# A change to a kernel

A Trainium2 kernel in Tile. Each change is traced through the code before it is run; then its result is given, and at the end why.

## The inputs

From the reference program:

~~~python
D_MODEL = 1024
BATCH = 1
SEQ = 256
DEPTH = 2
HEAD_DIM = 64
ROT_DIM = HEAD_DIM // 4
ROPE_THETA = 500000.0
NORM_EPS = 1e-6
NEG_INF = -1e30
MOBA_HEADS = 8
MOBA_BLOCK = 256
MOBA_TOPK = 3
MOBA_Q_CHUNK = 32
NSA_HEADS = 8
NSA_KV_HEADS = 2
NSA_GROUP = NSA_HEADS // NSA_KV_HEADS
NSA_CMP_LEN = 32
NSA_CMP_STRIDE = 16
NSA_CMP_HIDDEN = 256
NSA_SEL_BLOCK = 64
NSA_SEL_TOPK = 16
NSA_WINDOW = 512
NSA_Q_CHUNK = 32
NSA_FORCE = 1e4
DIFF_HEADS = 8
DIFF_QK_DIM = HEAD_DIM
DIFF_V_DIM = 2 * HEAD_DIM
DIFF_Q_CHUNK = 128
FFN_HIDDEN = -(-8 * D_MODEL // (3 * 256)) * 256
MOBA_W = MOBA_HEADS * HEAD_DIM
NSA_Q_W = NSA_HEADS * HEAD_DIM
NSA_KV_W = 3 * 2 * NSA_KV_HEADS * HEAD_DIM
NSA_GATE_W = 3 * NSA_HEADS
SPARSE_IN = 3 * MOBA_W + NSA_Q_W + NSA_KV_W + NSA_GATE_W
SPARSE_SPLITS = [MOBA_W, 2 * MOBA_W, 3 * MOBA_W, 3 * MOBA_W + NSA_Q_W, 3 * MOBA_W + NSA_Q_W + NSA_KV_W]
SPARSE_OUT = MOBA_W + NSA_Q_W
DIFF_OUT = DIFF_HEADS * DIFF_V_DIM
~~~

The reference program's inputs, by name, type and shape:

~~~text
x: float32 [1, 256, 1024]
c: float32 [1, 1024]
positions: int32 [1, 256]
ada_w: float32 [2, 1024, 6144]
ada_b: float32 [2, 6144]
attn_norm: float32 [2, 1024]
ffn_norm: float32 [2, 1024]
ffn_w_gate: float32 [2, 1024, 2816]
ffn_w_up: float32 [2, 1024, 2816]
ffn_w_down: float32 [2, 2816, 1024]
sp_w_in: float32 [1, 1024, 2840]
sp_w_out: float32 [1, 1024, 1024]
moba_q_norm: float32 [1, 64]
moba_k_norm: float32 [1, 64]
nsa_q_norm: float32 [1, 64]
nsa_k_norm: float32 [1, 3, 64]
nsa_cmp_pos: float32 [1, 2, 32, 64]
nsa_cmp_w1: float32 [1, 2, 32, 64, 256]
nsa_cmp_w2: float32 [1, 2, 256, 64]
diff_w_in: float32 [1, 1024, 3072]
diff_w_out: float32 [1, 1024, 1024]
diff_q_norm: float32 [1, 64]
diff_k_norm: float32 [1, 64]
diff_lambda: float32 [1, 4, 64]
diff_out_norm: float32 [1, 128]
~~~

## The kernel

This version passes the check below. Parts that the changes do not touch are left out, as marked.

~~~python
import math
from contextlib import ExitStack
import numpy as np
import concourse.bass as bass
import concourse.tile as tile
from concourse import bass_isa, mybir
from concourse._compat import with_exitstack
F32 = mybir.dt.float32
F32R = mybir.dt.float32r
I32 = mybir.dt.int32
AF = mybir.ActivationFunctionType
ALU = mybir.AluOpType
AX = mybir.AxisListType
P = 128
S = 256
D = 1024
FF = 2816
NT = S // P
KD = D // P
NEG = -1e30
EPS = 1e-6
RC = 0.703952253
RD = 1.68191391
RSEED = 520226633.0
TWO_PI = 2.0 * math.pi
C1 = 6.28125
C2 = float(np.float32(TWO_PI - C1))
C3 = float(np.float32(TWO_PI - C1 - C2))
RND = 12582912.0
WARM = 0
NQ = 2
def weave(*gens):
    live = [[g, n, 0] for g, n in gens]
    while live:
        live.sort(key=lambda e: (e[2] + 0.5) / e[1])
        e = live[0]
        try:
            next(e[0])
            e[2] += 1
        except StopIteration:
            live.remove(e)
def drain(g):
    for _ in g:
        pass
@with_exitstack
def tile_trunk(ctx: ExitStack, tc: tile.TileContext, x, c, positions, ada_w, ada_b, attn_norm, ffn_norm,
               ffn_w_gate, ffn_w_up, ffn_w_down, sp_w_in, sp_w_out, moba_q_norm, moba_k_norm, nsa_q_norm,
               nsa_k_norm, nsa_cmp_pos, nsa_cmp_w1, nsa_cmp_w2, diff_w_in, diff_w_out, diff_q_norm,
               diff_k_norm, diff_lambda, diff_out_norm, out):
    nc = tc.nc
    V, A, T, G = nc.vector, nc.scalar, nc.tensor, nc.gpsimd
    cp = ctx.enter_context(tc.tile_pool(name="cp", bufs=1))
    wp = ctx.enter_context(tc.tile_pool(name="wp", bufs=1))
    sp = ctx.enter_context(tc.tile_pool(name="sp", bufs=1))
    pp = ctx.enter_context(tc.tile_pool(name="pp", bufs=1, space=bass.MemoryType.PSUM))
    bank_tiles = [pp.tile([P, 512], F32, name=f"bank{i}") for i in range(8)]
    bank_at = {}
    def bank(*group):
        i = bank_at.get(group, 0)
        bank_at[group] = i + 1
        return bank_tiles[group[i % len(group)]]
    ACC, SC, TR, OT, CB = [], [], [], [], []
    PT = []
    def banks(acc, sc, tr, ot, cb=(), pt=()):
        ACC[:], SC[:], TR[:], OT[:], CB[:], PT[:] = acc, sc, tr, ot, cb, pt
    banks([0, 1, 2], [4, 5], [6, 7], [3], [3])
    FACC = (0, 1, 2, 3)
    FGU = (4, 5, 6, 7)
    uid = [0]
    def nm(s):
        uid[0] += 1
        return f"{s}{uid[0]}"
    def tmp(shape, tag, bufs, dt=F32):
        return sp.tile(shape, dt, name=nm(tag), tag=tag, bufs=bufs)
    dma = nc.sync.dma_start
    def gdma(*a):
        return tc.keep_in_program_order(nc.gpsimd.dma_start(*a))
    closed = {}
    chain = []
    def mm(o, lhsT, rhs, start, stop):
        ins = T.matmul(o, lhsT=lhsT, rhs=rhs, start=start, stop=stop).ins
        key = o.tensor.name
        if start and key in closed:
            tc.add_manual_dep(ins, closed[key], mybir.DependencyInfo(mybir.DependencyClass.NoSync,
                                                                    mybir.DependencyReason.DATA))
        if stop:
            closed[key] = ins.name
        if chain:
            if chain[0]:
                tc.add_manual_dep(ins, chain[0], mybir.DependencyInfo(mybir.DependencyClass.NoSync,
                                                                     mybir.DependencyReason.DATA))
            chain[0] = ins.name
        return ins
    cs_raw = cp.tile([P, 8], F32, name="cs_raw")
    xs = cp.tile([P, NT, D], F32, name="xs")
    ident = cp.tile([P, P], F32, name="ident")
    ones = cp.tile([P, P], F32, name="ones")
    G.memset(ones, 1.0)
    tc.keep_in_program_order(G.affine_select(out=ident, in_=ones, pattern=[[1, P]], compare_op=ALU.is_equal, fill=0.0,
                                             base=0, channel_multiplier=-1))
    bias = cp.tile([P, D], F32, name="bias")
    cth = cp.tile([P, 8], F32, name="cth")
    cs = cp.tile([P, 8], F32, name="cs")
    dma(cs_raw, c[0].rearrange("(p t) -> p t", t=8))
    A.activation(out=cth, in_=cs_raw, func=AF.Tanh, scale=0.5)
    V.scalar_tensor_tensor(out=cs, in0=cth, scalar=1.0, in1=cs_raw, op0=ALU.add, op1=ALU.mult)
    V.tensor_scalar(out=cs, in0=cs, scalar1=0.5, scalar2=None, op0=ALU.mult)
    def rsqrt(src, n, eps, sign=1.0, eng=None):
        w = tmp([P, 16], "rs_w", 4)[:, 0:n]
        y = tmp([P, 16], "rs_y", 6)[:, 0:n]
        a = tmp([P, 16], "rs_a", 4)[:, 0:n]
        b = tmp([P, 16], "rs_b", 4)[:, 0:n]
        E = eng or (V if n == 1 else G)
        def scalar(o, i, m, c_):
            E.tensor_scalar(out=o, in0=i, scalar1=m, scalar2=c_, op0=ALU.mult, op1=ALU.add)
        def mul(o, i0, i1):
            E.tensor_tensor(out=o, in0=i0, in1=i1, op=ALU.mult)
        def add_mul(o, i, c_, j):
            if E is V:
                V.scalar_tensor_tensor(out=o, in0=i, scalar=c_, in1=j, op0=ALU.add, op1=ALU.mult)
            else:
                G.tensor_scalar(out=i, in0=i, scalar1=c_, scalar2=None, op0=ALU.add)
                mul(o, i, j)
        def yyw():
            if n == 1:
                V.scalar_tensor_tensor(out=a, in0=y, scalar=w, in1=y, op0=ALU.mult, op1=ALU.mult)
            else:
                mul(a, y, y)
                mul(a, a, w)
        scalar(w, src, -RC, -RC * eps)
        scalar(y.bitcast(I32), w.bitcast(I32), -0.5, RSEED)
        yyw()
        add_mul(y, a, RD, y)
        yyw()
        scalar(b, a, sign * 0.375 / (RC * RC), sign * 1.25 / RC)
        mul(b, b, a)
        add_mul(y, b, sign * 1.875, y)
        return y
    def split(src, hi, lo):
        i1 = A.activation(out=hi, in_=src, func=AF.Copy)
        i2 = V.tensor_tensor(out=lo, in0=src, in1=hi.bitcast(F32), op=ALU.subtract)
        return i1, i2
    hold = []
    anc = []
    def after(i, j):
        tc.add_manual_dep(i.ins, j.ins.name, mybir.DependencyInfo(mybir.DependencyClass.NoSync,
                                                                 mybir.DependencyReason.DATA))
    def raw_tile():
        return wp.tile([P, 1024], F32, name=nm("raw"), tag="raw", bufs=5)
    FIRST = [("nkv", 2), ("nkv", 2), ("tok4", 2), ("tok4", 2), ("qTm", 1), ("kTm", 1), ("vm", 1), ("kTn", 1),
             ("mod", 2), ("mod", 2), ("qT", 1), ("ada_acc", 2), ("araw", 2), ("araw", 2), None]
    def first_raw():
        if not FIRST:
            return raw_tile()
        at = FIRST.pop(0)
        if at is None:
            return bias
        if at[0] == "araw":
            return wp.tile([P, 1024], F32, name=nm("araw"), tag="araw", bufs=2)
        return tmp([P, 1024], *at)
    ring = dict(more=[], n=0)
    def more_units(*pairs):
        ring.update(more=pairs, n=0)
    def unit_tiles():
        i = ring["n"] % (5 + len(ring["more"]))
        ring["n"] += 1
        if i < 5:
            return [wp.tile([P, 1024], F32R, name=nm(g), tag=g, bufs=5) for g in ("hi", "lo")]
        if ring["more"][i - 5][0] == "araw":
            return [wp.tile([P, 1024], F32R, name=nm(g), tag=g, bufs=2) for g in ("araw", "araw")]
        return [tmp([P, 1024], g, 2 if g in ("nkv", "tok4", "ada_acc", "mod") else 1, F32R) for g in ring["more"][i - 5]]
    def wunit(src, k, n):
        raw = raw_tile()
        hi, lo = unit_tiles()
        m = k * n
        dma(raw[:, 0:m].rearrange("p (k n) -> p k n", k=k), src)
        i1, i2 = split(raw[:, 0:m], hi[:, 0:m], lo[:, 0:m])
        if hold:
            h = hold.pop(0)
            if h:
                after(i1, h[1])
                after(i2, h[0])
        return (hi[:, 0:m].rearrange("p (k n) -> p k n", k=k), lo[:, 0:m].rearrange("p (k n) -> p k n", k=k))
    def mm3(o, sh, sl, mh, ml, first, last):
        mm(o, lhsT=sh, rhs=mh, start=first, stop=False)
        mm(o, lhsT=sh, rhs=ml, start=False, stop=False)
        mm(o, lhsT=sl, rhs=mh, start=False, stop=last)
    rows = {}
    cols = {}
    gcol = cp.tile([P, 4, 8], F32, name="gcol")
    bcol = cp.tile([P, 12, 8], F32, name="bcol")
    pend = []
    def settle():
        while pend:
            pend.pop(0)()
    def ada(i, j, pin=False, lag=3):
        acc = tmp([P, D], "ada_acc", 2)
        gate = j in (2, 5)
        if gate:
            A.activation(out=acc, in_=bias, func=AF.Copy, scale=ident[:, i * 6 + j:i * 6 + j + 1])
        src = ada_w[i].rearrange("(p t) n -> p t n", t=8)
        for k in range(8):
            raw = wp.tile([P, 1024], F32, name=nm("araw"), tag="araw", bufs=2)
            ld = dma(raw, src[:, k, j * D:(j + 1) * D])
            if pin:
                tc.keep_in_program_order(ld)
            if k == 0 and not gate:
                A.activation(out=acc, in_=raw, func=AF.Copy, scale=cs[:, 0:1])
            else:
                ins = V.scalar_tensor_tensor(out=acc, in0=raw, scalar=cs[:, k:k + 1], in1=acc, op0=ALU.mult,
                                             op1=ALU.add)
                tc.keep_in_program_order(ins)
            if k == lag:
                settle()
            yield
        def rows_done():
            m = rows[(i, j)] = tmp([P, D], "mod", 2)
            for f in range(2):
                b = bank(*(TR or FGU))
                fs = slice(f * 512, (f + 1) * 512)
                mm(b, lhsT=ones, rhs=acc[:, fs], start=True, stop=True)
                A.activation(out=m[:, fs], in_=b, func=AF.Copy)
        def cols_done():
            b = bank(*(TR or FGU))
            V.memset(b[:, 0:256], 0.0)
            for g in range(4):
                mm(b[32 * g:32 * g + 1, 0:256], lhsT=ones[:, 0:1], rhs=acc[:, g * 256:(g + 1) * 256], start=True,
                   stop=True)
            col_done(i, j, slice(0, 8), row_groups_T(b, b[:, 256:512]))
        pend.append(rows_done if gate else cols_done)
    def row_group_mm(b, k, srcs):
        for g, r in enumerate(srcs):
            mm(b[32 * g:32 * g + 1, 0:256], lhsT=cs[:, k:k + 1], rhs=r, start=(k == 0), stop=(k == 7))
    def row_groups_T(b, bt):
        row = tmp([P, 512], "w2k", 4)[:, 0:256]
        A.activation(out=row, in_=b[:, 0:256], func=AF.Copy)
        for e in range(2):
            T.transpose(out=bt[:, e * P:(e + 1) * P], in_=row[:, e * P:(e + 1) * P], identity=ident)
        return bt[:, 0:256].rearrange("p (e g r) -> p g e r", e=2, g=4)[:, :, :, 0]
    def ada_pe(i, j, b):
        src = ada_w[i].rearrange("(p t) n -> p t n", t=8)
        V.memset(b[:, 0:256], 0.0)
        for k in range(8):
            raw = raw_tile()
            dma(raw, src[:, k, j * D:(j + 1) * D])
            row_group_mm(b, k, [raw[:, g * 256:(g + 1) * 256] for g in range(4)])
            yield
        if j in (2, 5):
            m = rows[(i, j)] = tmp([P, D], "mod", 2)
            row = tmp([P, 512], "w2k", 4)[:, 0:256]
            A.activation(out=row, in_=b[:, 0:256], func=AF.Copy)
            for f in range(2):
                b = bank(*TR)
                for g in range(2):
                    r = slice(32 * (2 * f + g), 32 * (2 * f + g) + 1)
                    mm(b[:, g * 256:(g + 1) * 256], lhsT=ones[r, :], rhs=row[r, :], start=True, stop=True)
                A.activation(out=m[:, f * 512:(f + 1) * 512], in_=b, func=AF.Copy)
        else:
            col_done(i, j, slice(0, 8), row_groups_T(b, bank(*TR)))
        yield
    def col_done(i, j, ks, b):
        if (i, j) not in cols:
            cols[(i, j)] = cp.tile([P, 8], F32, name=nm("col"))
        o = cols[(i, j)][:, ks]
        gc = gcol[:, j // 4 * 2 + i, ks]
        bc = bcol[:, i * 6 + j, ks]
        if len(b.shape) == 3:
            o, gc, bc = (a.rearrange("p (g e) -> p g e", e=2) for a in (o, gc, bc))
        V.tensor_tensor(out=o, in0=b, in1=bc, op=ALU.add)
        if j in (1, 4):
            V.scalar_tensor_tensor(out=o, in0=o, scalar=1.0, in1=gc, op0=ALU.add, op1=ALU.mult)
    early = tmp([P, 512], "w2k", 4)[:, 0:P]
    def ada_first(q, acc_bank, col_bank):
        src = ada_w[0].rearrange("(p t) n -> p t n", t=8)[:, :, 0:2 * D].rearrange("p t (j n) -> p t j n", j=2)
        W = D // NQ
        m = W // P
        V.memset(acc_bank[:, 0:2 * P], 0.0)
        for k in range(8):
            raw = first_raw().rearrange("p (j n) -> p j n", j=2)
            dma(raw, src[:, k, :, q * W:(q + 1) * W])
            for g in range(m):
                mm(acc_bank[32 * g:32 * g + 1, 0:2 * P].rearrange("p (j n) -> p j n", j=2), lhsT=cs[:, k:k + 1],
                   rhs=raw[:, :, g * P:(g + 1) * P], start=(k == 0), stop=(k == 7))
            if q == 0 and k in (1, 3):
                dma(xs[:, k // 2, :], x[0, k // 2 * P:(k // 2 + 1) * P, :])
            if q == 0 and k == 2:
                dma(early[0:96, :], ada_b.rearrange("i (t p) -> (i t) p", p=P))
                for n, w in enumerate((attn_norm, ffn_norm)):
                    dma(early[96 + n * 16:112 + n * 16, :], w.rearrange("i (t p) -> (i t) p", p=P))
        if q == 0:
            T.transpose(out=col_bank[:, 0:P], in_=early, identity=ident)
            A.activation(out=bcol.rearrange("p n t -> p (n t)"), in_=col_bank[:, 0:96], func=AF.Copy)
# ... lines 293 to 301 left out
    def sumsq_x(t, f, ss, junk):
        fs = slice(f * 512, (f + 1) * 512)
        A.activation(out=junk[:, fs], in_=xs[:, t, fs], func=AF.Square, accum_out=ss[:, f:f + 1])
    def norm_stats(t, ss, xn):
        s1 = tmp([P, 1], "ss1", 2)
        V.tensor_tensor(out=s1, in0=ss[:, 0:1], in1=ss[:, 1:2], op=ALU.add)
        r = rsqrt(s1, 1, D * EPS)
        i1 = A.activation(out=xn[:, 0:512], in_=xs[:, t, 0:512], func=AF.Copy, scale=r)
        i2 = V.tensor_scalar(out=xn[:, 512:1024], in0=xs[:, t, 512:1024], scalar1=r, scalar2=None, op0=ALU.mult)
        return i2, i1
    def norm_T(t, f, xn, b):
        for k in range(4):
            T.transpose(out=(b[k % 2] if type(b) is tuple else b)[:, k * P:(k + 1) * P], in_=xn[:, f * 512 + k * P:f * 512 + (k + 1) * P], identity=ident)
    def norm_out(i, js, t, f, b, ht):
        sh, sc = cols[(i, js)], cols[(i, js + 1)]
        hf = tmp([P, 4, P], "w2k", 4)
        for k in range(4):
            kk = f * 4 + k
            if k % 2:
                V.tensor_scalar(out=hf[:, k, :], in0=(b[1] if type(b) is tuple else b)[:, k * P:(k + 1) * P], scalar1=sc[:, kk:kk + 1],
                                scalar2=sh[:, kk:kk + 1], op0=ALU.mult, op1=ALU.add)
                ks = slice(k - 1, k + 1)
                h = split(hf[:, ks], ht[0][:, ks, t * P:(t + 1) * P], ht[1][:, ks, t * P:(t + 1) * P])
            else:
                A.activation(out=hf[:, k, :], in_=(b[0] if type(b) is tuple else b)[:, k * P:(k + 1) * P], func=AF.Identity, scale=sc[:, kk:kk + 1],
                             bias=sh[:, kk:kk + 1])
        return h[1], h[0]
    def big():
        return sp.tile([P, 4, S], F32R, name=nm("bigT"), tag="bigT", bufs=6)
    def new_hts():
        return [(big(), big()) for _ in range(2)]
    HOLD = {(0, 3): (4, 0, 4, 0, 0), (1, 0): (0, 0, 0, 0, 0), (1, 3): (4, 0, 4, 0, 0)}
    def res_norm(t, bs, g, i, js, hts):
        last = hts is None
        ss = tmp([P, 2], "ss2", 2)
        xn = tmp([P, D], "xn", 2)
        for f in range(2):
# ... lines 339 to 342 left out
            if last:
                dma(out[0, t * P:(t + 1) * P, fs], xs[:, t, fs])
            else:
                sumsq_x(t, f, ss, xn)
        if not last:
            h = norm_stats(t, ss, xn)
            n0, n1, n2, n3, n4 = HOLD[(i, js)]
            if t == 0:
                hold[:] = [None] * n0 + [h] * n1
            else:
                hold.extend([h] * n3)
            for f in range(2):
                b = bank(6, 7)
                norm_T(t, f, xn, b)
                h = norm_out(i, js, t, f, b, hts[f])
            hold.extend([h] * (n4 if t else n2))
    def proj_units(w, c0, n, us):
        return [wunit(w[u * 256:(u + 1) * 256, c0:c0 + n].rearrange("(k p) n -> p k n", p=P), 2, n) for u in us]
    def proj_mm(hts, o, t, u, wu):
        hi, lo = wu
        ts = slice(t * P, (t + 1) * P)
        for kk in range(2):
            k = u * 2 + kk
            hh, hl = hts[k // 4]
            mm3(o, hh[:, k % 4, ts], hl[:, k % 4, ts], hi[:, kk, :], lo[:, kk, :], k == 0, k == KD - 1)
    def proj(hts, w, c0, n, done, t_outer=False):
        bs = [bank(*ACC) for _ in range(NT)]
        if t_outer:
            us = proj_units(w, c0, n, range(4))
            for t in range(NT):
                for u in range(4):
                    proj_mm(hts, bs[t][:, 0:n], t, u, us[u])
                yield
        else:
            for u in range(4):
                wu, = proj_units(w, c0, n, [u])
# ... lines 379 to 382 left out
    BS = [[bank_tiles[t * 2 + f] for f in range(2)] for t in range(NT)]
    def row_mm(t, k, ah, al, wu, first, last, fs=(0, 1)):
        hi, lo = wu
        for f in fs:
            c = slice(f * 512, (f + 1) * 512)
            mm3(BS[t][f], ah, al, hi[:, 0, c], lo[:, 0, c], first, last)
    def row_unit(w, k):
        return wunit(w[k * P:(k + 1) * P, :].rearrange("(k p) n -> p k n", p=P), 1, D)
    def out_proj(ots, w, order, g, nxt, pre=()):
        n = len(order)
        def one(t, m, wu, fs=(0, 1)):
            k = order[m]
            oh, ol = ots[k // 4]
            ts = slice(t * P, (t + 1) * P)
            row_mm(t, k, oh[:, k % 4, ts], ol[:, k % 4, ts], wu, m == 0, m == n - 1, fs)
        H = (3, 3)[nxt[0]]
        for m in range(H):
            wu = pre[m] if m < len(pre) else row_unit(w, order[m])
            for t in range(NT):
                one(t, m, wu)
            yield
        us = [pre[m] if m < len(pre) else row_unit(w, order[m]) for m in range(H, n)]
        for t in range(NT):
            chain[:] = chain or [None]
            for fs in ((0,), (1,)):
                for m in range(H, n):
                    one(t, m, us[m - H], fs)
            if t:
                chain[:] = []
            res_norm(t, BS, g, *nxt)
            yield
    def ffn(i, hts, nxt, before_tail):
        acts = {}
        NJ = FF // 256
        def gu_units(j, w):
            return [wunit(w[u * 512:(u + 1) * 512, j * 256:(j + 1) * 256].rearrange("(k p) n -> p k n", p=P), 4, 256)
                    for u in range(2)]
        def swish(dst, bg, bu):
            A.activation(out=dst, in_=bg, func=AF.Silu)
            V.tensor_tensor(out=dst, in0=dst, in1=bu, op=ALU.mult)
        def act_tile(j):
            act = tmp([P, 1024], ("qTm", "kTm", "vm")[j % 3], 1, F32R)
            acts[j] = (act[:, 0:512], act[:, 512:1024])
            return acts[j]
        def gate_up_first(js):
# ... lines 428 to 430 left out
            for t in range(NT):
                ts = slice(t * P, (t + 1) * P)
                for j in js:
                    ah, al = (a.rearrange("p (f n) -> p f n", f=2) for a in acts[j])
                    b = bank(4, 5)
                    for e in range(2):
                        for k in range(KD):
                            hi, lo = us[j][e][k // 4]
                            hh, hl = hts[k // 4]
                            mm3(b[:, e * 256:(e + 1) * 256], hh[:, k % 4, ts], hl[:, k % 4, ts], hi[:, k % 4, :],
                                lo[:, k % 4, :], k == 0, k == KD - 1)
                    th = tmp([P, 512], "w2k", 4)[:, 0:256]
                    swish(th, b[:, 0:256], b[:, 256:512])
# ... lines 444 to 448 left out
        def gate_up(j):
            res = []
            for w in (ffn_w_gate[i], ffn_w_up[i]):
                us = gu_units(j, w)
                b = bank(*FGU)
                for f in range(2):
                    for k in range(KD):
                        hi, lo = us[k // 4]
                        hh, hl = hts[k // 4]
                        cc = slice(f * P, (f + 1) * P)
                        mm3(b[:, f * S:(f + 1) * S], hi[:, k % 4, cc], lo[:, k % 4, cc], hh[:, k % 4, :],
                            hl[:, k % 4, :], k == 0, k == KD - 1)
                res.append(b)
# ... lines 462 to 465 left out
        def down_mm(t, k, wu, fs=(0, 1)):
            ah, al = acts[k // 2]
            cc = slice((k % 2) * S + t * P, (k % 2) * S + (t + 1) * P)
            row_mm(t, k, ah[:, cc], al[:, cc], wu, k == 0, k == FF // P - 1, fs)
        def down(j):
            for k in (2 * j, 2 * j + 1):
                wu = row_unit(ffn_w_down[i], k)
                for t in range(NT):
                    down_mm(t, k, wu)
                yield
        F, L = 2, 3
# ... lines 477 to 497 left out
    def sumsq(src, heads, dst):
        sq = tmp([P, 512], "w2k", 4)[:, 0:heads * 64].rearrange("p (h d) -> p h d", d=64)
        A.activation(out=sq, in_=src, func=AF.Square)
        V.tensor_reduce(out=dst, in_=sq, axis=AX.X, op=ALU.add)
    def rot(dst, src, t, tab, heads):
        u = tmp([P, 8, 16], "rot", 2)[:, 0:heads]
        V.tensor_tensor(out=u[:, :, 0:8], in0=src[:, :, 8:16],
                        in1=rn[:, t, tab:tab + 1, 0:8].broadcast_to([P, heads, 8]), op=ALU.mult)
        V.tensor_tensor(out=u[:, :, 8:16], in0=src[:, :, 0:8],
                        in1=rn[:, t, tab:tab + 1, 8:16].broadcast_to([P, heads, 8]), op=ALU.mult)
        V.tensor_tensor(out=dst[:, :, 0:16], in0=src[:, :, 0:16],
                        in1=rc[:, t, tab:tab + 1, :].broadcast_to([P, heads, 16]), op=ALU.mult)
        V.tensor_tensor(out=dst[:, :, 0:16], in0=dst[:, :, 0:16], in1=u, op=ALU.add)
    def tok4():
        a = tmp([P, 1024], "tok4", 2)
        return [a[:, t * 512:(t + 1) * 512] for t in range(NT)]
    def transpose4(src, dst, scale):
        b = bank(*(PT or TR))
        for k in range(4):
            T.transpose(out=b[:, k * P:(k + 1) * P], in_=src[:, k * P:(k + 1) * P], identity=ident)
        A.activation(out=dst, in_=b.rearrange("p (k n) -> p k n", k=4), func=AF.Copy, scale=scale)
    def evac(bs, heads=8):
        ss = tmp([P, NT, 8], "ss", 2)
        rs = [a.rearrange("p (h d) -> p h d", d=64) for a in tok4()]
        for t in range(NT):
            b3 = bs[t].rearrange("p (h d) -> p h d", d=64)
            kr = rs[t]
            A.activation(out=kr, in_=b3, func=AF.Copy)
            sumsq(b3, heads, ss[:, t, :])
        return rs, ss.rearrange("p t h -> p (t h)")
    def prep_q(qT, nrs, tab, scale):
        def done(bs):
            qs, ss = evac(bs)
            yield
            r = rsqrt(ss, 16, 64 * EPS, -1.0, None)
            for t in range(NT):
                rot(qs[t], qs[t], t, tab, 8)
                transpose4(qs[t].rearrange("p h d -> p (h d)"), qT[:, :, t * P:(t + 1) * P], scale)
            G.tensor_copy(out=nrs.rearrange("p t h -> p (t h)"), in_=r)
            yield
        return done
    def prep_k(kT, tab, scale):
        def done(bs):
            ks, ss = evac(bs)
            yield
            r = rsqrt(ss, 16, 64 * EPS, 1.0, None)
            for t in range(NT):
                V.tensor_tensor(out=ks[t], in0=ks[t],
                                in1=r[:, t * 8:(t + 1) * 8].unsqueeze(2).broadcast_to([P, 8, 64]), op=ALU.mult)
                rot(ks[t], ks[t], t, tab, 8)
                transpose4(ks[t].rearrange("p h d -> p (h d)"), kT[:, :, t * P:(t + 1) * P], scale)
                yield
        return done
    def prep_v(v):
        def done(bs):
            for t in range(NT):
                A.activation(out=v[t], in_=bs[t], func=AF.Copy)
            yield
        return done
    def setup_rope():
        brow = tmp([P, 512], "w2k", 4)
        posi = cp.tile([NT, P], I32, name="posi")
# ... lines 560 to 567 left out
        gq = cp.tile([P, 8, 16], F32, name="gq")
# ... lines 569 to 571 left out
        pos_r = cp.tile([NT, P], F32, name="pos_r")
# ... lines 573 to 577 left out
        ang = cp.tile([P, 2, NT, 8], F32, name="ang")
        red = cp.tile([P, 2, NT, 8], F32, name="red")
        trig = cp.tile([P, 2, NT, 8], F32, name="trig")
# ... lines 581 to 594 left out
        nsin = cp.tile([P, NT, 8], F32, name="nsin")
# ... lines 596 to 602 left out
    def setup_small(h):
        ga = cp.tile([6, 2, 64], F32, name="ga")
        gb = cp.tile([6, 2, 64], F32, name="gb")
        g8 = cp.tile([6, 1], F32, name="g8")
# ... lines 607 to 622 left out
        lsum = cp.tile([P, 2], F32, name="lsum")
        lscr = cp.tile([P, 64], F32, name="lscr")
# ... lines 625 to 634 left out
        zeros = cp.tile([P, 16], F32, name="zeros")
# ... lines 636 to 645 left out
    LAM_INIT = 0.8 - 0.6 * float(np.exp(-0.3))
    fcol = cp.tile([P, 6], F32, name="fcol")
    rc = cp.tile([P, NT, 8, 16], F32, name="rc")
    rn = cp.tile([P, NT, 8, 16], F32, name="rn")
    nlam = cp.tile([P, 1], F32, name="nlam")
    lamp = tmp([P, 512], "od", 2)[:, 0:256].rearrange("p (a d) -> p a d", a=4)
    gout = cp.tile([P, P], F32, name="gout")
    posn = cp.tile([64, 64], F32, name="posn")
    w2s = cp.tile([P, 2, 2, 64], F32, name="w2s")
    w2d = cp.tile([P, 2, 2, 64], F32, name="w2d")
    maskc = cp.tile([P, S], F32, name="maskc")
    maskm = cp.tile([P, NT, 16], F32, name="maskm")
    valid0 = cp.tile([P, 16], F32, name="valid0")
    blk = cp.tile([P, 8], F32, name="blk")
    def fc(n):
        return fcol[:, n:n + 1]
    def softmax_maps(qks, nrs):
        bs = [bank(*SC) for _ in qks]
        for n in range(2):
            for b, (qh, kh) in zip(bs, qks):
                if n == 0:
                    mm(b[:, 0:P], lhsT=qh[:, 0:P], rhs=kh[:, 0:P], start=True, stop=True)
                else:
                    mm(b[:, P:P + S], lhsT=qh[:, P:S], rhs=kh, start=True, stop=True)
        res = [(tmp([P, 384], "s", 4), tmp([P, 2], "sm", 6)) for _ in qks]
# ... lines 671 to 678 left out
    SEG = ((0, P), (P, S))
    def normalise(s, sm):
        for t, (o, n) in enumerate(SEG):
            if t == 0:
                A.activation(out=s[:, o:o + n], in_=s[:, o:o + n], func=AF.Copy, scale=sm[:, t:t + 1])
            else:
                V.tensor_scalar(out=s[:, o:o + n], in0=s[:, o:o + n], scalar1=sm[:, t:t + 1], scalar2=None,
                                op0=ALU.mult)
    def transpose_map(s):
        b = bank(*TR)
        for k in range(3):
            T.transpose(out=b[:, k * P:(k + 1) * P], in_=s[:, k * P:(k + 1) * P], identity=ident)
        pT = tmp([P, 384], "pT", 4)
        A.activation(out=pT[:, 0:384], in_=b[:, 0:384], func=AF.Copy)
        return pT
    def av(os, vs, pTs, first, last):
        for o, v, pT in zip(os, vs, pTs):
            mm(o, lhsT=v(0), rhs=pT[:, 0:S], start=first, stop=False)
        for o, v, pT in zip(os, vs, pTs):
            mm(o[:, P:S], lhsT=v(1), rhs=pT[:, S:S + P], start=False, stop=last)
    def nsa_first(hts):
        w = sp_w_in[0]
        spec = [(1536, 512, (0, 1)), (2048, 512, (2, 3)), (2560, 280, (4, 5))]
        xn = [tmp([P, D], "xn", 2) for _ in range(NT)]
        def out_half(f):
            for t in range(NT):
                b = bank_tiles[6 + t if f or not t else 5]
                norm_T(t, f, xn[t], b)
                lst[:] = [norm_out(0, 0, t, f, b, hts[f])]
        lst = []
        def half(n, f, wus=None):
            c0, w_, bi = spec[n]
            for e in range(2):
                u = 2 * f + e
                wu = wus[e] if wus else proj_units(w, c0, w_, [u])[0]
                for t in range(NT):
                    proj_mm(hts, bank_tiles[bi[t]][:, 0:w_], t, u, wu)
        def stats():
            for t in range(NT):
                ss = tmp([P, 2], "ss2", 2)
                for e in range(2):
                    sumsq_x(t, e, ss, xn[t])
                norm_stats(t, ss, xn[t])
# ... lines 722 to 737 left out
    def nsa_phase(hts):
        qT = tmp([P, 1024], "qT", 1).rearrange("p (k n) -> p k n", k=4)
        nrs = tmp([P, NT, 8], "nrs", 2)
        kvt = [tmp([P, 1024], "nkv", 2)[:, 0:768] for _ in range(NT)]
        kv = [a.rearrange("p (v r n) -> p v r n", v=2, r=3) for a in kvt]
        kr, vv = ([a.rearrange("p (v r g d) -> p v r g d", v=2, r=3, g=2)[:, e] for a in kvt] for e in range(2))
        gts = tmp([P, NT, 24], "gts", 1)
        def kv_done(part):
            def done(bs):
                nb = 2 if part == 0 else 1
                r0 = 0 if part == 0 else 2
                ss = tmp([P, NT, nb, 2], "ss", 2)
                for t in range(NT):
# ... lines 751 to 769 left out
        it = nsa_first(hts)
        qd = prep_q(qT, nrs, 2, fc(0))(next(it))
        next(qd)
        k0 = kv_done(0)(next(it))
# ... lines 774 to 779 left out
        yield
        kT = tmp([P, 1024], "kTn", 1).rearrange("p (r g n) -> p r g n", r=2, g=2)
        kd = []
        k4 = tok4()
        for t in range(NT):
            kd.append(k4[t].rearrange("p (a r d) -> p a r d", r=2, d=64))
# ... lines 786 to 806 left out
        for v in range(2):
            b = bank(*TR)
            for t in range(NT):
                T.transpose(out=b[:, t * P:(t + 1) * P],
                            in_=(kr if v == 0 else vv)[t][:, 0].rearrange("p g d -> p (g d)"), identity=ident)
            kp = tmp([P, 512], "w2k", 4)[:, 0:256].rearrange("p (g n) -> p g n", g=2)
            for g in range(2):
                for par in range(2):
                    A.activation(out=kp[par * 64:(par + 1) * 64, g, :],
                                 in_=b[g * 64:(g + 1) * 64, 0:S].rearrange("p (j two) -> p j two", two=2)[:, :, par],
                                 func=AF.Copy, scale=fcol[g * 64:(g + 1) * 64, 1:2] if v == 0 else 1.0)
            xb = tmp([P, 512], "od", 2)[:, 0:480].rearrange("p (t g n) -> p t g n", t=16, g=2)
            for g in range(2):
# ... lines 820 to 826 left out
            for u in range(4):
                raw = raw_tile().rearrange("p (k n) -> p k n", k=4)
                dma(raw, w1[u * 512:(u + 1) * 512, :].rearrange("(k p) n -> p k n", p=P))
                for kk in range(4):
                    k = u * 4 + kk
                    mm(b[0:30, 0:256], lhsT=xb[:, k].rearrange("p g n -> p (g n)"), rhs=raw[:, kk, :],
                       start=(k == 0), stop=(k == 15))
                yield
# ... lines 835 to 845 left out
            if v == 0:
# ... lines 847 to 849 left out
                for half in range(2):
                    hs = slice(half * 64, (half + 1) * 64)
                    A.activation(out=kcT[hs, :, half, 0:15], in_=bo[hs, 0:30].rearrange("p (g n) -> p g n", g=2),
                                 func=AF.Copy)
            else:
                vc = tmp([P, 512], "w2k", 4)[0:16, 0:P].rearrange("p (g d) -> p g d", g=2)
                for g in range(2):
# ... lines 857 to 873 left out
        for t in range(NT):
            for pr in range(4):
                o = (t * 4 + pr) * 32
                mm(b[:, o:o + 32], lhsT=qT[:, pr, t * P:(t + 1) * P],
                   rhs=kcT[:, pr // 2].rearrange("p h n -> p (h n)"), start=True, stop=True)
        for t in range(NT):
# ... lines 880 to 901 left out
        yield
        box.update(qT=qT, nrs=nrs, kT=kT, vv=vv, gts=gts, vblk=vblk, pcT=pcT)
    box = {}
    def nsa_heads(oh, ol):
        qT, nrs, kT, vv, gts, vblk, pcT = (box[k] for k in ("qT", "nrs", "kT", "vv", "gts", "vblk", "pcT"))
        for pr in range(4):
            g = pr // 2
            ob = bank(*OT)
            os = [ob[e * 64:(e + 1) * 64, 0:S] for e in range(2)]
            for br in range(2):
                res = softmax_maps([(qT[e * 64:(e + 1) * 64, pr, :], kT[e * 64:(e + 1) * 64, br, g, :])
                                    for e in range(2)],
                                   [lambda t, h=pr * 2 + e: nrs[:, t, h:h + 1] for e in range(2)])
                pTs = []
                for e, (s, sm) in enumerate(res):
                    V.reciprocal(out=sm, in_=sm)
                    V.tensor_tensor(out=sm, in0=sm, in1=gts[:, :, (1 + br) * 8 + pr * 2 + e], op=ALU.mult)
                    normalise(s, sm)
                    pTs.append(transpose_map(s))
                yield
                av(os, [lambda kc: vv[kc][:, 1 + br, g, :]] * 2, pTs, br == 0, False)
            for e, o in enumerate(os):
                mm(o, lhsT=vblk[:, pr * 2 + e, :], rhs=pcT, start=False, stop=True)
            anc.append(split(ob[:, 0:S], oh[:, pr, :], ol[:, pr, :])[::-1])
            yield
    def moba_proj(hts):
        w = sp_w_in[0]
        qT = tmp([P, 1024], "qTm", 1).rearrange("p (k n) -> p k n", k=4)
        kT = tmp([P, 1024], "kTm", 1).rearrange("p (k n) -> p k n", k=4)
        vt = tmp([P, NT, 512], "vm", 1)
        v = [vt[:, t, :] for t in range(NT)]
        nrs = tmp([P, NT, 8], "nrs", 2)
        box2.update(qT=qT, kT=kT, v=v, nrs=nrs)
        yield from proj(hts, w, 512, 512, prep_k(kT, 1, fc(4)))
        yield from proj(hts, w, 0, 512, prep_q(qT, nrs, 0, 1.0))
        yield from proj(hts, w, 1024, 512, prep_v(v))
    box2 = {}
    def moba_heads(oh, ol):
        qT, kT, v, nrs = (box2[k] for k in ("qT", "kT", "v", "nrs"))
        for pr in range(4):
            res = softmax_maps([(qT[e * 64:(e + 1) * 64, pr, :], kT[e * 64:(e + 1) * 64, pr, :]) for e in range(2)],
                               [lambda t, h=pr * 2 + e: nrs[:, t, h:h + 1] for e in range(2)])
            pTs = []
            for s, sm in res:
                V.reciprocal(out=sm, in_=sm)
                normalise(s, sm)
                pTs.append(transpose_map(s))
            yield
            ob = bank(*OT)
            av([ob[e * 64:(e + 1) * 64, 0:S] for e in range(2)],
               [lambda kc, h=pr * 2 + e: v[kc][:, h * 64:(h + 1) * 64] for e in range(2)], pTs, True, True)
            anc.append(split(ob[:, 0:S], oh[:, pr, :], ol[:, pr, :])[::-1])
            yield
    def diff_proj(hts, part, st):
        w = diff_w_in[0]
        qT = tmp([P, 1024], "qT" if part == 0 else "qTm", 1).rearrange("p (k n) -> p k n", k=4)
        kT = tmp([P, 1024], "kTn" if part == 0 else "kTm", 1).rearrange("p (k n) -> p k n", k=4)
        if part == 0:
            vt = tmp([P, NT, 512], "vm", 1)
            v = [vt[:, t, :] for t in range(NT)]
        else:
            v = [tmp([P, 1024], "nkv", 2)[:, 0:512] for _ in range(NT)]
        nrs = tmp([P, NT, 8], "nrs", 2)
        st[part] = (qT, kT, v, nrs)
        yield from proj(hts, w, 1024 + part * 512, 512, prep_k(kT, 7, fc(5)), part == 0)
        yield from proj(hts, w, part * 512, 512, prep_q(qT, nrs, 6, 1.0))
        yield from proj(hts, w, 2048 + part * 512, 512, prep_v(v))
    def diff_heads(part, st, oh, ol):
        qT, kT, v, nrs = st[part]
        def finish(pr, od, ss):
            r = rsqrt(ss, 4, P * EPS, 1.0, V)
            for h2 in range(2):
                hh = pr * 2 + h2
                b = bank(3)
                for t in range(NT):
                    V.scalar_tensor_tensor(out=od[:, h2, t, :], in0=od[:, h2, t, :],
                                           scalar=r[:, h2 * 2 + t:h2 * 2 + t + 1], in1=gout, op0=ALU.mult, op1=ALU.mult)
                    T.transpose(out=b[:, t * P:(t + 1) * P], in_=od[:, h2, t, :], identity=ident)
                anc.append(split(b[:, 0:S], oh[:, hh, :], ol[:, hh, :])[::-1])
                yield
        prev = None
        for pr in range(2):
            od = tmp([P, 512], "od", 2).rearrange("p (h t d) -> p h t d", h=2, t=NT)
            ss = tmp([P, 4], "dss", 3)
            for h2 in range(2):
                hh = pr * 2 + h2
                ps = softmax_maps([(qT[e * 64:(e + 1) * 64, hh, :], kT[e * 64:(e + 1) * 64, hh, :]) for e in range(2)],
                                  [lambda t, h=hh * 2 + e: nrs[:, t, h:h + 1] for e in range(2)])
                yield
                (s0, m0), (s1, m1) = ps
                V.reciprocal(out=m1, in_=m1)
                V.scalar_tensor_tensor(out=m1, in0=m1, scalar=nlam, in1=m0, op0=ALU.mult, op1=ALU.mult)
                V.reciprocal(out=m0, in_=m0)
                for t, (o, n) in enumerate(SEG):
                    V.scalar_tensor_tensor(out=s0[:, o:o + n], in0=s1[:, o:o + n], scalar=m1[:, t:t + 1],
                                           in1=s0[:, o:o + n], op0=ALU.mult, op1=ALU.add)
                aT = transpose_map(s0)
                ob = bank(*OT)
                vh = lambda kc: v[kc][:, hh * P:(hh + 1) * P]
                mm(ob[:, 0:P], lhsT=aT[:, 0:P], rhs=vh(0), start=True, stop=True)
                mm(ob[:, P:S], lhsT=aT[:, P:S], rhs=vh(0), start=True, stop=False)
                mm(ob[:, P:S], lhsT=aT[:, S:S + P], rhs=vh(1), start=False, stop=True)
                sq = tmp([P, 512], "w2k", 4)
                for t in range(NT):
                    A.activation(out=od[:, h2, t], in_=ob[:, t * P:(t + 1) * P], func=AF.Copy, scale=m0[:, t:t + 1])
                    A.activation(out=sq[:, t * P:(t + 1) * P], in_=od[:, h2, t], func=AF.Square,
                                 accum_out=ss[:, h2 * 2 + t:h2 * 2 + t + 1])
                yield
                if prev is not None:
                    yield from prev
                    prev = None
            fin = finish(pr, od, ss)
            if pr == 0:
                prev = fin
            else:
                yield from fin
    def first(g, n):
        for _ in range(n):
            if next(g, g) is g:
                return
            yield
    def late(*gens):
        for g in gens:
            yield from g
    hts = new_hts()
    np_ = nsa_phase(hts)
    next(np_)
    on = (big(), big())
    om = (big(), big())
    nh = nsa_heads(*on)
    weave((late(np_, first(nh, 6)), 22), (moba_proj(hts), 20), (ada(0, 2, pin=True), 9))
    hts = new_hts()
    banks([], [0, 1, 2], [4, 5], [6, 7])
    settle()
    more_units()
    ordr = [4, 5, 6, 7, 0, 1, 2, 3]
    pre = [row_unit(sp_w_out[0], ordr[m]) for m in range(1)]
    weave((late(nh, moba_heads(*om)), 22), (late(*[ada_pe(0, j, bank_tiles[3]) for j in (4, 3)]), 14))
    more_units(('qT', 'kTn'), ('tok4', 'tok4'))
    banks([], [], FGU, [])
    ring.update(n=len(pre))
    drain(out_proj([om, on], sp_w_out[0], ordr, rows[(0, 2)], (0, 3, hts), pre))
    nxt = new_hts()
    mods = [ada(0, 5), ada(1, 1), ada(1, 0), ada(1, 2), ada(1, 4), ada(1, 3)]
    more_units(("qT", "kTn"), ("nkv", "nkv"), ("tok4", "tok4"))
    weave((ffn(0, hts, (1, 0, nxt), settle), 45), (late(*mods), 54))
    settle()
    hts = nxt
    st = {}
    banks([0, 1, 2], [4, 5], [6, 7], [3])
    more_units()
    drain(diff_proj(hts, 0, st))
    more_units()
    oa = (big(), big())
    weave((diff_heads(0, st, *oa), 12), (diff_proj(hts, 1, st), 18))
    ob_ = (big(), big())
    hts = new_hts()
    more_units(('qT', 'kTn'), ('tok4', 'tok4'))
    banks([], [0, 1, 2], [4, 5], [6, 7])
    drain(diff_heads(1, st, *ob_))
    banks([], [], FGU, [])
    drain(out_proj([oa, ob_], diff_w_out[0], range(8), rows[(1, 2)], (1, 3, hts)))
    more_units(("qT", "kTn"), ("nkv", "nkv"), ("tok4", "tok4"))
    weave((ffn(1, hts, (0, 0, None), settle), 45), (ada(1, 5), 30))
_INS = ['x', 'c', 'positions', 'ada_w', 'ada_b', 'attn_norm', 'ffn_norm', 'ffn_w_gate', 'ffn_w_up', 'ffn_w_down',
        'sp_w_in', 'sp_w_out', 'moba_q_norm', 'moba_k_norm', 'nsa_q_norm', 'nsa_k_norm', 'nsa_cmp_pos', 'nsa_cmp_w1',
        'nsa_cmp_w2', 'diff_w_in', 'diff_w_out', 'diff_q_norm', 'diff_k_norm', 'diff_lambda', 'diff_out_norm']
_OUTS = [((1, S, D), 'float32')]
def kernel(**inputs):
    import numpy as _np
    import concourse.bacc as _bacc
    import concourse.tile as _tile
    from concourse import mybir as _mybir
    from concourse.bass_utils import run_bass_kernel_spmd as _run
    nc = _bacc.Bacc("TRN2", target_bir_lowering=False, num_devices=1)
    arrays, args = {}, []
    for name in _INS:
        a = _np.ascontiguousarray(inputs[name])
        arrays[f"in_{name}_dram"] = a
        args.append(nc.dram_tensor(f"in_{name}_dram", a.shape, _mybir.dt.from_np(a.dtype), kind="ExternalInput").ap())
    for i, (shape, dtype) in enumerate(_OUTS):
        dt = _mybir.dt.from_np(_np.dtype(dtype))
        args.append(nc.dram_tensor(f"out_{i}_dram", shape, dt, kind="ExternalOutput").ap())
    with _tile.TileContext(nc, schedule_with_timeline_sim=True) as tc:
        tile_trunk(tc, *args)
    r = _run(nc, [arrays], core_ids=[0])
    got = tuple(r.results[0][f"out_{i}_dram"] for i in range(len(_OUTS)))
    return got[0]
~~~

## The check

Each version is built for the chip and then run in the instruction-level simulator with its race detector on. The run must end, and the outputs must be finite and agree with the reference within bounds. A version can fail by a data race, a semaphore race, a deadlock, NaN or inf, wrong values, a read of memory that it has not written, or a refusal by the build. The simulator fills memory that was never written with NaN and refuses most reads of bytes that still belong to an earlier tile. Tile gives a tile its slot at its first write; tiles of one tag take their slots in the order in which the code first writes them, while other ready work may be reordered; a deadlock over slots is found when the kernel is built. The race detector takes semaphore waits and drains, with what follows from them, as order. Queue order serves between TensorE's matmuls and transposes, except in the row-tile case below; on another engine it does not order a compute instruction's write after an earlier compute instruction's read, whatever the distance. It also counts as data races, when nothing orders them, two engines on one PSUM bank and 32-partition quadrant, reads included; two matmuls from different row tiles of one tiling mode into one bank and quadrant; and two Pool instructions in which different Q7 cores both read or both write the same 16 partitions, the cores being counted from each operand's start partition. A wait on an engine's compute instruction covers its earlier compute instructions. Most reads of SBUF or PSUM bytes last written under another tensor's name are refused, padding included.

## Change 1, to the kernel above

~~~diff
--- before.py
+++ after.py
@@ -146,7 +146,7 @@
         tc.add_manual_dep(i.ins, j.ins.name, mybir.DependencyInfo(mybir.DependencyClass.NoSync,
                                                                  mybir.DependencyReason.DATA))
     def raw_tile():
-        return wp.tile([P, 1024], F32, name=nm("raw"), tag="raw", bufs=5)
+        return wp.tile([P, 1024], F32, name=nm("raw"), tag="raw", bufs=3)
     FIRST = [("nkv", 2), ("nkv", 2), ("tok4", 2), ("tok4", 2), ("qTm", 1), ("kTm", 1), ("vm", 1), ("kTn", 1),
              ("mod", 2), ("mod", 2), ("qT", 1), ("ada_acc", 2), ("araw", 2), ("araw", 2), None]
     def first_raw():
@@ -158,22 +158,29 @@
         if at[0] == "araw":
             return wp.tile([P, 1024], F32, name=nm("araw"), tag="araw", bufs=2)
         return tmp([P, 1024], *at)
-    ring = dict(more=[], n=0)
-    def more_units(*pairs):
-        ring.update(more=pairs, n=0)
+    R6 = ("ring",) * 6
+    units = dict(first=[], cyc=list(R6), n=0)
+    def plan(first, cyc):
+        units.update(first=list(first), cyc=list(cyc), n=0)
     def unit_tiles():
-        i = ring["n"] % (5 + len(ring["more"]))
-        ring["n"] += 1
-        if i < 5:
-            return [wp.tile([P, 1024], F32R, name=nm(g), tag=g, bufs=5) for g in ("hi", "lo")]
-        if ring["more"][i - 5][0] == "araw":
-            return [wp.tile([P, 1024], F32R, name=nm(g), tag=g, bufs=2) for g in ("araw", "araw")]
-        return [tmp([P, 1024], g, 2 if g in ("nkv", "tok4", "ada_acc", "mod") else 1, F32R) for g in ring["more"][i - 5]]
+        if units["first"]:
+            at = units["first"].pop(0)
+        else:
+            at = units["cyc"][units["n"] % len(units["cyc"])]
+            units["n"] += 1
+        if at == "ring":
+            n = units["r"] = (units.get("r", -1) + 1) % 6
+            return [(wp, f"{g}{n}", 1) for g in ("hi", "lo")]
+        n = dict(araw=2, nkv=2, tok4=2, ada_acc=2)
+        return [(wp if g == "araw" else sp, g, n.get(g, 1)) for g in (at if type(at) is tuple else (at, at))]
     def wunit(src, k, n):
-        raw = raw_tile()
-        hi, lo = unit_tiles()
+        ht, lt = unit_tiles()
         m = k * n
+        hi = ht[0].tile([P, 1024], F32R, name=nm(ht[1]), tag=ht[1], bufs=ht[2])
+        once = lt[2] == 1
+        raw = lt[0].tile([P, 1024], F32, name=nm(lt[1]), tag=lt[1], bufs=1) if once else raw_tile()
         dma(raw[:, 0:m].rearrange("p (k n) -> p k n", k=k), src)
+        lo = lt[0].tile([P, 1024], F32R, name=nm(lt[1]), tag=lt[1], bufs=lt[2])
         i1, i2 = split(raw[:, 0:m], hi[:, 0:m], lo[:, 0:m])
         if hold:
             h = hold.pop(0)
@@ -1024,6 +1031,7 @@
         for g in gens:
             yield from g
     hts = new_hts()
+    FFN_PLAN = (("nkv", "araw") + R6 + (("qT", "kTn"), "tok4"), ("nkv",) + R6 + (("qT", "kTn"), "tok4"))
     np_ = nsa_phase(hts)
     next(np_)
     on = (big(), big())
@@ -1033,35 +1041,33 @@
     hts = new_hts()
     banks([], [0, 1, 2], [4, 5], [6, 7])
     settle()
-    more_units()
+    plan((), R6)
     ordr = [4, 5, 6, 7, 0, 1, 2, 3]
     pre = [row_unit(sp_w_out[0], ordr[m]) for m in range(1)]
     weave((late(nh, moba_heads(*om)), 22), (late(*[ada_pe(0, j, bank_tiles[3]) for j in (4, 3)]), 14))
-    more_units(('qT', 'kTn'), ('tok4', 'tok4'))
+    plan(R6[1:] + (('qT', 'kTn'), 'tok4'), R6)
     banks([], [], FGU, [])
-    ring.update(n=len(pre))
     drain(out_proj([om, on], sp_w_out[0], ordr, rows[(0, 2)], (0, 3, hts), pre))
     nxt = new_hts()
     mods = [ada(0, 5), ada(1, 1), ada(1, 0), ada(1, 2), ada(1, 4), ada(1, 3)]
-    more_units(("qT", "kTn"), ("nkv", "nkv"), ("tok4", "tok4"))
+    plan(*FFN_PLAN)
     weave((ffn(0, hts, (1, 0, nxt), settle), 45), (late(*mods), 54))
     settle()
     hts = nxt
     st = {}
     banks([0, 1, 2], [4, 5], [6, 7], [3])
-    more_units()
+    plan((), R6 + ("araw", "ada_acc"))
     drain(diff_proj(hts, 0, st))
-    more_units()
     oa = (big(), big())
     weave((diff_heads(0, st, *oa), 12), (diff_proj(hts, 1, st), 18))
     ob_ = (big(), big())
     hts = new_hts()
-    more_units(('qT', 'kTn'), ('tok4', 'tok4'))
+    plan(R6 + (('qT', 'kTn'), 'tok4'), R6)
     banks([], [0, 1, 2], [4, 5], [6, 7])
     drain(diff_heads(1, st, *ob_))
     banks([], [], FGU, [])
     drain(out_proj([oa, ob_], diff_w_out[0], range(8), rows[(1, 2)], (1, 3, hts)))
-    more_units(("qT", "kTn"), ("nkv", "nkv"), ("tok4", "tok4"))
+    plan(*FFN_PLAN)
     weave((ffn(1, hts, (0, 0, None), settle), 45), (ada(1, 5), 30))
 _INS = ['x', 'c', 'positions', 'ada_w', 'ada_b', 'attn_norm', 'ffn_norm', 'ffn_w_gate', 'ffn_w_up', 'ffn_w_down',
         'sp_w_in', 'sp_w_out', 'moba_q_norm', 'moba_k_norm', 'nsa_q_norm', 'nsa_k_norm', 'nsa_cmp_pos', 'nsa_cmp_w1',
~~~

### Trace

1. The diff, hunk by hunk.
- `raw_tile`: tag "raw" in pool `wp` goes from 5 slots to 3.
- `ring`/`more_units` become `units`/`plan`. `unit_tiles` now returns two (pool, tag, bufs) triples instead of tiles. The "hi" and "lo" tags with 5 slots each become twelve tags, hi0..hi5 and lo0..lo5, with one slot each.
- `wunit`: `hi` comes from the first triple. If the second triple has one slot, `raw` is a tile of that tag; otherwise `raw` is `raw_tile()`. `lo` is then a new tile of the second tag.
- The main body: `more_units(...)` and `ring.update` become `plan(...)`, and `FFN_PLAN` is added. "araw", "ada_acc", "nkv", "tok4", "qT" and "kTn" may carry units. One later `more_units()` is removed.
- No PSUM bank, hand-written semaphore or matmul operand shape changes.

2. Space in `wp`. A [P, 1024] fp32 tile takes 4096 bytes per partition. Before: raw 5, hi 5, lo 5, araw 2, which is 17 slots or 69632 bytes. After: raw 3, hi0..5 6, lo0..5 6, araw 2, again 17 slots. In `sp` the named tags already hold [P, 1024] tiles ("qT", "kTn", "tok4", "nkv") or [P, D] ("ada_acc"), with the same slot counts: `n.get(g, 1)` gives 2 for nkv, tok4 and ada_acc, and 1 for qT and kTn. Growth is nil.

3. The counter by hand, before the first `plan`. `first` is empty, `cyc` is six "ring" entries, and `r` is absent. The first call computes (-1+1)%6 = 0, giving hi0/lo0; the sixth gives hi5/lo5; the seventh gives hi0/lo0 again. `r` survives `plan`, so the rotation continues across phases. Both triples have bufs 1, so `once` is true for every ring unit.

4. The first ring unit, traced. The calls are:
`ht, lt = unit_tiles()` gives ("hi0", 1) and ("lo0", 1).
`raw = lt[0].tile([P, 1024], F32, ..., tag=lt[1], bufs=1) if once else raw_tile()` makes tile R of tag lo0.
`dma(raw[:, 0:m]..., src)` is R's first write, so R takes the only lo0 slot.
`lo = lt[0].tile([P, 1024], F32R, ..., tag=lt[1], bufs=lt[2])` makes tile L, a second tile of lo0, with no slot yet.
`i1` reads R and writes hi0.
`i2 = V.tensor_tensor(out=lo, in0=src, in1=hi.bitcast(F32), op=ALU.subtract)` reads R and makes the first write of L.

5. Can L get its slot? L is given one at its first write, which is `i2`. The tag has one slot and R holds it. R's release depends on all of R's accessors: the DMA, `i1` and `i2`. So the release waits for `i2`, and `i2` needs the slot that the release frees. One instruction is both the last reader of R and the first writer of L, and the loop has length two.

6. Does any line open that loop? `lo` is a separate `tile()` call with its own name, not a view of `raw`; a `raw.bitcast(F32R)` output would leave one tile and need no second slot, but the diff has none. A second slot in lo0 would do it, but `bufs=lt[2]` is 1. Calling `tile()` after the DMA changes nothing, because the slot is taken at the write and not at the call. The only escape would be a builder that hands a slot over inside one instruction, which no line shows.

7. Is the arithmetic in place otherwise harmful? Were the slot handed over, the Vector engine would read and write the same addresses in step. The Trainium skill's VectorE page gives `tensor_tensor` no two-port mode, so the half-way split of 2×_2P does not arise. `hi` comes from `i1`, a data dependence for `i2`. Values would be sound, so this place holds only the slot question.

8. When is it met? `proj_units` calls `wunit`, and `proj` and `row_unit` reach it too. `moba_proj` runs `proj` with 512 columns, before any `plan`, so its units are ring units. Lines of `nsa_first` are left out, but its printed `half` calls `proj_units` as well. The loop therefore stands in the first unit of the kernel, on every schedule.

9. Units with two-slot tags. "nkv" gives (sp, nkv, 2) twice, so `once` is false: hi and lo take both slots and `raw` comes from tag "raw", which has three. `i2` then reads raw and writes another tag, so no loop forms. Both slots need earlier nkv tiles to be finished, as in the old pair ("nkv", "nkv").

10. "araw" beside `ada`. `FFN_PLAN` puts one "araw" pair into `first`, second in the list. In the FFN weave, `ada` writes araw tiles too, with two slots. The unit's two tiles are freed after its matmuls, and later ada loads queue behind them. The matmuls need `hts` and banks, and the first units come before the tail; the `gate_up_first` and tail lines are left out, so this stays unsettled and is no basis for a verdict.

11. The pair ("qT", "kTn") has one slot each, so `raw` goes into kTn and `lo` follows it in kTn: the same loop as step 5. The out_proj plan `R6[1:] + (('qT', 'kTn'), 'tok4')` has eight entries for the seven units after `pre`, so its counts hold.

12. Other classes. `raw` is written by DMA before both readers, and hi by `i1` before `i2`, so no unwritten read shows. No new cross-engine access to a PSUM bank was added. With only 3 raw slots, the raw users in `ada_pe` and in the compression loop (4 loads) merely wait for earlier matmuls.

13. Weighing. The loop of steps 4 to 6 is present at the first ring unit and does not depend on timing; the araw question is only possible and comes later. What remains open is whether the builder accepts a tile replaced in its slot by the very instruction that reads it. By the stated rule of slots at first write and release after all accessors, the forecast is a deadlock found while the kernel is built.

Verdict before the run: it deadlocks (chance of passing: 40 in 100).

### Result

The version deadlocked.

~~~text
DeadlockException: Deadlock detected!
Tile lo042_303 (needed by I-305, InstTensorTensor from kernel.py::141) is waiting for a slot of tag 'lo0' of pool 'wp' (bufs=1); all of that tag's slots are held by lo041_301.
Tile lo145_309 (needed by I-311, InstTensorTensor from kernel.py::141) is waiting for a slot of tag 'lo1' of pool 'wp' (bufs=1); all of that tag's slots are held by lo144_307.
Tile lo248_315 (needed by I-317, InstTensorTensor from kernel.py::141) is waiting for a slot of tag 'lo2' of pool 'wp' (bufs=1); all of that tag's slots are held by lo247_313.
Tile lo351_321 (needed by I-323, InstTensorTensor from kernel.py::141) is waiting for a slot of tag 'lo3' of pool 'wp' (bufs=1); all of that tag's slots are held by lo350_319.
Tile lo454_327 (needed by I-329, InstTensorTensor from kernel.py::141) is waiting for a slot of tag 'lo4' of pool 'wp' (bufs=1); all of that tag's slots are held by lo453_325.
Tile lo557_333 (needed by I-335, InstTensorTensor from kernel.py::141) is waiting for a slot of tag 'lo5' of pool 'wp' (bufs=1); all of that tag's slots are held by lo556_331.
Tile raw153_923 (needed by I-924, InstDMACopy from kernel.py::836) is waiting for a slot of tag 'raw' of pool 'wp' (bufs=3); all of that tag's slots are held by raw139_856, raw143_880, raw148_907.
If the tiles on a line above must be live at the same time, raise bufs= for their tag or give some of them another tag.
  line 1091, in kernel: with _tile.TileContext(nc, schedule_with_timeline_sim=True) as tc:
~~~

## Why change 1 failed

Another version passed the same check. Against the failing version:

~~~diff
--- before.py
+++ after.py
@@ -27,7 +27,7 @@
 C2 = float(np.float32(TWO_PI - C1))
 C3 = float(np.float32(TWO_PI - C1 - C2))
 RND = 12582912.0
-WARM = 0
+INPLACE = False
 NQ = 2
 def weave(*gens):
     live = [[g, n, 0] for g, n in gens]
@@ -177,7 +177,7 @@
         ht, lt = unit_tiles()
         m = k * n
         hi = ht[0].tile([P, 1024], F32R, name=nm(ht[1]), tag=ht[1], bufs=ht[2])
-        once = lt[2] == 1
+        once = INPLACE and lt[2] == 1
         raw = lt[0].tile([P, 1024], F32, name=nm(lt[1]), tag=lt[1], bufs=1) if once else raw_tile()
         dma(raw[:, 0:m].rearrange("p (k n) -> p k n", k=k), src)
         lo = lt[0].tile([P, 1024], F32R, name=nm(lt[1]), tag=lt[1], bufs=lt[2])
~~~

`wunit` puts two tiles into one one-slot tag. For the ring unit lo0, `raw` is `lt[0].tile([P, 1024], F32, ..., tag=lt[1], bufs=1)`, and `dma(raw[:, 0:m]...)` is its first write, so it (lo041_301) takes the slot. `lo`, lo042_303, is a separate tile of the same tag. Its first write is the subtract in `split`, `V.tensor_tensor(out=lo, in0=src, ...)`, named I-305. That same instruction is the last reader of `raw`. The slot is freed only after the subtract, and the subtract cannot be placed without the slot.

The deciding rule is from the check's text and the message: a tile gets its slot at its first write, and another tile holding the tag's only slot blocks it. The message shows the same pair for lo1 to lo5. The last line, raw153_923 waiting while three "raw" tiles hold their slots, is likely a consequence, since the passing version also has `bufs=3`.

In the kernel before the change `raw` had its own tag "raw", so `lo` never competed with it. `INPLACE = False` with `once = INPLACE and lt[2] == 1` makes `once` false always, so `raw` comes from `raw_tile()` again. That cures the loop for the ring tags and for kTn; it does not merely silence it.

On a chip. The build stops while the instructions are being ordered, so no program exists and nothing reaches a chip.

The trace in hindsight. The forecast was right, by the right cause; steps 4 to 6 decided it, and I-305 with lo041_301 and lo042_303 is exactly their pair. Step 11 is false: it says the out_proj plan "has eight entries for the seven units after `pre`". `R6[1:]` has 5, plus 2 makes seven entries for seven units. Its conclusion that the counts hold stands.

The result settles step 6's doubt: the builder does not hand a slot over inside one instruction. Step 10's "araw" doubt rested partly on the left-out `gate_up_first` lines; the passing version keeps that plan, so it did not deadlock there. The space total of step 2, 17 slots and 69632 bytes before and after, recounts correctly.

To carry over. When a change makes a staging tile and the result computed from it share a tag with one slot, check whether the result's first write is also a read of the staging tile: two separate `tile()` calls then wait on each other, though the same bytes could have been reused.
